# Two-layer decoder with gated recurrence, attention variants, gated FFN and convolution

A Trainium2 kernel in Tile, and a series of changes to it. Each change is traced through the code, then its result is given.

The residual stream stays feature-major in four `hT` tiles until `token_major`, and each projection but the forget gate's streams weight columns from HBM through `raw` tiles that `pump` splits into `hi` and `lo` halves for three matmuls per product. `fm` and `tm` accumulate a projection over its k-tiles in a two-bank `pm` tile and call `step()` after each k-tile, which advances one Python generator in each of two lanes. The generators interleave recurrence, attention, convolution, norms and gating on VectorE, ScalarE, GpSimd and spare TensorE time. Most intermediates share tag `s` of pool `gp` with 32 slots, where a tile takes its slot at its first write and gives it back after its last access. Semaphores derived from the recorded accesses order the engines, and the code's own order is the schedule.

## The inputs

The reference program's inputs, by name, type and shape:

~~~text
x: float32 [1, 256, 2048]
p: float32 [1, 1, 256, 256]
ln_mix_pre: float32 [1, 2048]
w_in: float32 [1, 2048, 7168]
lb_logits: float32 [1, 1024]
hgrn_norm: float32 [1, 1024]
w_out: float32 [1, 2048, 2048]
ln_mix_post: float32 [1, 2048]
ln_ffn_pre: float32 [1, 2048]
w_up: float32 [1, 2048, 11264]
conv_w: float32 [1, 3, 11264]
conv_b: float32 [1, 11264]
w_down: float32 [1, 5632, 2048]
ln_ffn_post: float32 [1, 2048]
w_pe: float32 [1, 256, 2048]
w_pg: float32 [1, 2048, 2048]
mem_2: float32 [1, 256, 2048]
norm_g_2: float32 [1, 2048]
mem_norm_g_2: float32 [1, 2048]
w_in_2: float32 [1, 2048, 6664]
b_f_2: float32 [1, 8]
conv_w_2: float32 [1, 31, 512]
conv_b_2: float32 [1, 512]
conv_ln_g_2: float32 [1, 512]
conv_ln_b_2: float32 [1, 512]
w_conv_pw_2: float32 [1, 512, 512]
w_mem_kv_2: float32 [1, 2048, 1024]
w_out_2: float32 [1, 2048, 2048]
final_g_2: float32 [2048]
~~~

## The kernel

This version passes the check below.

~~~python
from collections import deque
from contextlib import ExitStack
import numpy as np
import concourse.bass as bass
import concourse.tile as tile
from concourse import mybir
from concourse._compat import with_exitstack
F32 = mybir.dt.float32
F32R = mybir.dt.float32r
U32 = mybir.dt.uint32
AF = mybir.ActivationFunctionType
ALU = mybir.AluOpType
AX = mybir.AxisListType
T = 256
D = 2048
DFF = 5632
KT = 16
EPS = 1e-6
SCALE = 128.0 ** -0.5
NEG = -1.0e30
LEVELS = (1, 2, 4, 8, 16, 32, 64)
VECS = [
    ("ln_mix_pre", 16), ("lb_logits", 8), ("hgrn_norm", 8), ("ln_mix_post", 16), ("ln_ffn_pre", 16),
    ("conv_w", 264), ("conv_b", 88), ("ln_ffn_post", 16), ("norm_g_2", 16), ("mem_norm_g_2", 16),
    ("conv_w_2", 124), ("conv_b_2", 4), ("conv_ln_g_2", 4), ("conv_ln_b_2", 4),
]
VOFF = {}
_o = 0
for _n, _w in VECS:
    VOFF[_n] = _o
    _o += _w
NVEC = _o
C_TRI, C_CAUS, C_LNC, C_LV = 0, 128, 256, 640
NCONST = 640 + 64 * len(LEVELS)
def constants():
    c = np.zeros((128, NCONST), np.float32)
    i = np.arange(128)
    c[:, C_TRI:C_TRI + 128] = i[:, None] <= i[None, :]
    c[:, C_CAUS:C_CAUS + 128] = np.where(i[None, :] <= i[:, None], 0.0, NEG)
    t = np.arange(256)
    d = t[:, None] - t[None, :]
    n = (d >= 0) * ((d <= 128) * 1.0 + ((d <= 512) & (d % 4 == 0)) + ((d <= 2048) & (d % 16 == 0)))
    lnc = np.where(n > 0, np.log(np.maximum(n, 1.0)), NEG).astype(np.float32)
    c[:, C_LNC:C_LNC + 128] = lnc[:128, :128]
    c[:, C_LNC + 128:C_LNC + 384] = lnc[128:]
    for n, L in enumerate(LEVELS):
        t = i[i // L % 2 == 1]
        c[:, C_LV + 64 * n:C_LV + 64 * (n + 1)] = (i[:, None] // (2 * L) == t // (2 * L)) & (i[:, None] // L % 2 == 0)
    return c
def selectors():
    c = np.zeros((8, 1024), np.float32)
    for h in range(8):
        c[h, 128 * h:128 * (h + 1)] = 1.0
    return c
@with_exitstack
def body(ctx: ExitStack, tc: tile.TileContext, A: dict, out: bass.AP):
    nc = tc.nc
    pe, dve, act, pool, sp = nc.tensor, nc.vector, nc.scalar, nc.gpsimd, nc.sync
    cp = ctx.enter_context(tc.tile_pool(name="cp", bufs=1))
    rp = ctx.enter_context(tc.tile_pool(name="rp", bufs=3))
    wp = ctx.enter_context(tc.tile_pool(name="wp", bufs=4))
    gp = ctx.enter_context(tc.tile_pool(name="gp", bufs=32))
    qp = ctx.enter_context(tc.tile_pool(name="qp", bufs=6))
    st = ctx.enter_context(tc.tile_pool(name="st", bufs=20))
    pm = ctx.enter_context(tc.tile_pool(name="pm", bufs=2, space=bass.MemoryType.PSUM))
    pb = ctx.enter_context(tc.tile_pool(name="pb", bufs=4, space=bass.MemoryType.PSUM))
    cst = cp.tile([128, NCONST], F32, name="cst")
    vec = cp.tile([128, NVEC], F32, name="vec")
    ones = cp.tile([128, 128], F32, name="ones")
    epst = cp.tile([128, 1], F32, name="epst")
    bft = cp.tile([8, 1], F32, name="bft")
    mkT = cp.tile([128, 4, T], F32, name="mkT")
    mv = cp.tile([128, 2, 512], F32, name="mv")
    ident = cp.tile([128, 128], F32, name="ident")
    wfl = cp.tile([128, KT, 8], F32, name="wfl")
    def V(name, i, n=1):
        return vec[:, VOFF[name] + i:VOFF[name] + i + n]
    def G(name, shape=(128, 4, T), dt=F32):
        return gp.tile(list(shape), dt, tag="s", name=name)
    def Q1(name, n=T):
        return qp.tile([128, n], F32, tag="q", name=name)
    def small(n, name="sm"):
        return st.tile([128, 16], F32, tag="sm", name=name)[:, 0:n]
    def PM(name, shape=(128, 4, T)):
        return pm.tile(list(shape), F32, tag="m", name=name)
    def PB(name, shape):
        return pb.tile(list(shape), F32, tag="b", name=name)
    def bc(ap, n, axis=1):
        return ap.unsqueeze(axis).to_broadcast([ap.shape[0], n, ap.shape[1]] if axis == 1 else [ap.shape[0], ap.shape[1], n])
    def f32(ap):
        return ap.bitcast(F32)
    class Pair:
        def __init__(self, name, shape=(128, 4, T)):
            self.hi, self.lo = G(name + "h", shape, F32R), G(name + "l", shape, F32R)
        def put(self, ix, src):
            act.copy(out=self.hi[ix], in_=src)
            dve.tensor_tensor(out=self.lo[ix], in0=src, in1=f32(self.hi[ix]), op=ALU.subtract)
        def put_scaled(self, ix, src, col):
            act.activation(out=self.hi[ix], in_=src, func=AF.Copy, scale=col)
            dve.scalar_tensor_tensor(out=self.lo[ix], in0=src, scalar=col, in1=f32(self.hi[ix]), op0=ALU.mult, op1=ALU.subtract)
    ALL = slice(None)
    chunks = deque()
    raws = deque()
    pieces = deque()
    def queue_cols(w, k_tiles, c0, order=None, n=512, per=4):
        starts = order if order is not None else range(0, k_tiles, per)
        for k0 in starts:
            nk = min(per, k_tiles - k0)
            chunks.append((w[k0 * 128:(k0 + nk) * 128, c0:c0 + n].rearrange("(k p) f -> p k f", p=128), nk, k0))
    def load(most=3):
        while chunks and len(raws) < most:
            src, nk, k0 = chunks.popleft()
            t = rp.tile([128, nk, 512], F32, tag="raw", name="raw")
            sp.dma_start(out=t, in_=src)
            raws.append([t, nk, k0, 0])
    def pump(ahead=3):
        while len(pieces) < ahead:
            load()
            if not raws:
                return
            t, nk, k0, at = raws[0]
            if len(chunks) + len(raws) <= KT // 4:
                hi, lo = G("lwh", (128, 2, 512), F32R), G("lwl", (128, 2, 512), F32R)
            else:
                hi = wp.tile([128, 2, 512], F32R, tag="hi", name="hi")
                lo = wp.tile([128, 2, 512], F32R, tag="lo", name="lo")
            n = min(2, nk - at)
            src = t[:, at:at + n, :]
            act.copy(out=hi[:, 0:n, :], in_=src)
            dve.tensor_tensor(out=lo[:, 0:n, :], in0=src, in1=f32(hi[:, 0:n, :]), op=ALU.subtract)
            pieces.append((hi, lo, k0 + at, n))
            raws[0][3] += n
            if raws[0][3] == nk:
                raws.popleft()
                load()
    def next_piece():
        pump(1)
        p = pieces.popleft()
        return p
    w_in, w_out, w_up, w_down = (A[n][0] for n in ("w_in", "w_out", "w_up", "w_down"))
    w_pe, w_pg, w_in2, w_pw = (A[n][0] for n in ("w_pe", "w_pg", "w_in_2", "w_conv_pw_2"))
    w_kv, w_out2 = A["w_mem_kv_2"][0], A["w_out_2"][0]
    HF, HQ, HI, HG, AQ, AK, AV = 1024, 0, 2048, 3072, 4096, 5120, 6144
    queue_cols(w_in, 1, HF)
    queue_cols(w_in, 2, HF, (1,))
    queue_cols(w_in, 4, HF, (2,))
    queue_cols(w_in, KT, HF, (4, 8, 12))
    for c in (HQ, HI, HF + 512, HQ + 512, HI + 512, AQ, AK, AV, AQ + 512, AK + 512, AV + 512, HG, HG + 512):
        queue_cols(w_in, KT, c)
    KO = (8, 12, 0, 4)
    for g in range(4):
        queue_cols(w_out, KT, g * 512, KO)
    queue_cols(w_kv, KT, 0)
    queue_cols(w_kv, KT, 512)
    for j in range(11):
        queue_cols(w_up, KT, j * 512)
        queue_cols(w_up, KT, DFF + j * 512)
    for g in range(4):
        queue_cols(w_down, 44, g * 512)
    for g in range(4):
        queue_cols(w_pe, 2, g * 512)
    for g in range(4):
        queue_cols(w_pg, KT, g * 512)
    CA, CB, CG, FQ, FK, FV, FL, FG, MQ, MG = 0, 512, 1024, 1536, 2560, 3584, 4608, 4616, 5640, 6152
    ORDER2 = (CB, CA, FQ, FK, FV, FQ + 512, FK + 512, FV + 512, MQ, FG, FG + 512, MG, CG)
    for c in ORDER2:
        queue_cols(w_in2, KT, c)
    queue_cols(w_pw, 4, 0)
    YO = (4, 8, 12, 0)
    for g in range(4):
        queue_cols(w_out2, KT, g * 512, YO)
    lanes = (deque(), deque())
    def spawn(g, lane=0):
        lanes[lane].append(g)
        return g
    def step():
        for lane in lanes:
            for _ in range(len(lane)):
                g = lane.popleft()
                try:
                    next(g)
                    lane.append(g)
                    break
                except StopIteration:
                    continue
    def until(g, cond):
        while not cond():
            next(g)
    def join(*gs):
        for g in gs:
            while any(g in lane for lane in lanes):
                step()
    def fm(rhs, n_k=KT, need=None):
        ps = PM("fm")
        done = 0
        while done < n_k:
            hi, lo, k0, n = next_piece()
            if need is not None:
                need(k0)
            for kk in range(n):
                k = k0 + kk
                u, i = rhs[k // 4], k % 4
                for f in range(4):
                    fs = slice(f * 128, (f + 1) * 128)
                    pe.matmul(ps[:, f, :], lhsT=hi[:, kk, fs], rhs=u.hi[:, i, :], start=(done == 0 and f % 2 == 0),
                              stop=False, skip_group_check=True)
                    pe.matmul(ps[:, f, :], lhsT=hi[:, kk, fs], rhs=u.lo[:, i, :], start=False, stop=False,
                              skip_group_check=True)
                    pe.matmul(ps[:, f, :], lhsT=lo[:, kk, fs], rhs=u.hi[:, i, :], start=False, stop=(done == n_k - 1),
                              skip_group_check=True)
                done += 1
                if kk == 0:
                    pump()
                step()
        return ps
    def tm(lhs, n_k=KT, need=None):
        ps = PM("tm", (128, 2, 512))
        done = 0
        while done < n_k:
            hi, lo, k0, n = next_piece()
            if need is not None:
                need(k0)
            for kk in range(n):
                k = k0 + kk
                u, i = lhs[k // 4], k % 4
                for t in range(2):
                    ts = slice(t * 128, (t + 1) * 128)
                    pe.matmul(ps[:, t, :], lhsT=u.hi[:, i, ts], rhs=hi[:, kk, :], start=(done == 0), stop=False)
                    pe.matmul(ps[:, t, :], lhsT=u.hi[:, i, ts], rhs=lo[:, kk, :], start=False, stop=False)
                    pe.matmul(ps[:, t, :], lhsT=u.lo[:, i, ts], rhs=hi[:, kk, :], start=False, stop=(done == n_k - 1))
                done += 1
                if kk == 0:
                    pump()
                step()
        return ps
    def rms(ss, n, width, name):
        r = small(width, name)
        act.activation(out=r, in_=ss, func=AF.Sqrt, scale=1.0 / n, bias=epst[:, 0:1])
        dve.reciprocal(out=r, in_=r)
        return r
    def scaled(ps, rb, name):
        z = G(name)
        dve.tensor_tensor(out=z, in0=ps, in1=bc(rb, 4), op=ALU.mult)
        return z
    def token_scaled(ps, r, name):
        z = G(name, (128, 2, 512))
        for t in range(2):
            act.activation(out=z[:, t, :], in_=ps[:, t, :], func=AF.Copy, scale=r[:, t:t + 1])
        return z
    def row_to_col(rb, name):
        r = cp.tile([128, 2], F32, name=name)
        jk = Q1("jk")
        for t in range(2):
            ts = slice(t * 128, (t + 1) * 128)
            dve.tensor_tensor(out=jk[:, ts], in0=rb[:, ts], in1=ident, op=ALU.mult)
            dve.tensor_reduce(out=r[:, t:t + 1], in_=jk[:, ts], axis=AX.X, op=ALU.add)
        return r
    mixT = [None] * 4
    gates, on_t, hst = {}, {}, {}
    def hgrn(hh):
        f, q, v = hst.pop((hh, "f")), hst.pop((hh, "q")), hst.pop((hh, "v"))
        k = G("hk")
        dve.tensor_scalar(out=k, in0=f, scalar1=-1.0, scalar2=1.0, op0=ALU.mult, op1=ALU.add)
        yield
        SD = G("SD", (128, 2, 4, 128))
        SO = G("SO", (128, 4, 128))
        Q = G("hQ")
        dve.tensor_tensor(out=Q, in0=q, in1=f, op=ALU.mult)
        yield
        for b in range(2):
            sl = slice(b * 128, (b + 1) * 128)
            ps = PB("sc", (128, 4, 128))
            for h in range(4):
                pe.matmul(ps[:, h, :], lhsT=k[:, h, sl], rhs=q[:, h, sl], start=True, stop=True)
            yield
            dve.tensor_tensor(out=SD[:, b], in0=ps, in1=bc(ident, 4), op=ALU.mult)
        yield
        tot = f.rearrange("p h t -> p (h t)")
        kf = k.rearrange("p h t -> p (h t)")
        Qf = Q.rearrange("p h t -> p (h t)")
        for n, L in enumerate(LEVELS):
            ps = []
            for b in range(2):
                sl = slice(b * 128, (b + 1) * 128)
                ps.append(PB("sc", (128, 4, 128)))
                for h in range(4):
                    pe.matmul(ps[b][:, h, :], lhsT=k[:, h, sl], rhs=Q[:, h, sl], start=True, stop=True)
            yield
            m = cst[:, C_LV + 64 * n:C_LV + 64 * (n + 1)].bitcast(U32).rearrange("p (n l) -> p n l", l=L)
            m = m.unsqueeze(1).to_broadcast([128, 4, 64 // L, L])
            Qv = Qf.rearrange("p (n a l) -> p n a l", a=2, l=L)[:, :, 1, :]
            kv = kf.rearrange("p (n a l) -> p n a l", a=2, l=L)[:, :, 0, :]
            tv = tot.rearrange("p (n a) -> p n a", a=2)
            t0, t1 = tv[:, :, 0], tv[:, :, 1]
            dve.tensor_tensor(out=Qv, in0=Qv, in1=bc(t0, L, 2), op=ALU.mult)
            yield
            dve.tensor_tensor(out=kv, in0=kv, in1=bc(t1, L, 2), op=ALU.mult)
            if L < 64:
                nt = G("tot", (128, 512 // L))
                dve.tensor_tensor(out=nt, in0=t0, in1=t1, op=ALU.mult)
                tot = nt
            yield
            for b in range(2):
                dve.copy_predicated(out=SD[:, b].rearrange("p h (n a l) -> p h n a l", a=2, l=L)[:, :, :, 1, :], mask=m,
                                    data=ps[b].rearrange("p h (n a l) -> p h n a l", a=2, l=L)[:, :, :, 1, :])
            yield
        ps = PB("sc", (128, 4, 128))
        for h in range(4):
            pe.matmul(ps[:, h, :], lhsT=k[:, h, 0:128], rhs=Q[:, h, 128:256], start=True, stop=True)
        act.copy(out=SO, in_=ps)
        yield
        yield
        ss = small(8, "hss")
        ops = []
        for t in range(2):
            o = PB("o", (128, 4, 128))
            for h in range(4):
                vs = slice(h * 128, (h + 1) * 128)
                if t == 0:
                    pe.matmul(o[:, h, :], lhsT=SD[:, 0, h, :], rhs=v[:, 0, vs], start=True, stop=True)
                else:
                    pe.matmul(o[:, h, :], lhsT=SO[:, h, :], rhs=v[:, 0, vs], start=True, stop=False)
                    pe.matmul(o[:, h, :], lhsT=SD[:, 1, h, :], rhs=v[:, 1, vs], start=False, stop=True)
            ops.append(o)
            yield
            jk = G("junk", (128, 4, 128))
            for h in range(4):
                act.activation(out=jk[:, h, :], in_=o[:, h, :], func=AF.Square, accum_out=ss[:, 4 * t + h:4 * t + h + 1])
                if h % 2:
                    yield
        r = rms(ss, 128, 8, "hr")
        yield
        on = G("on", (128, 2, 4, 128))
        for t in range(2):
            dve.tensor_tensor(out=on[:, t], in0=ops[t], in1=bc(r[:, 4 * t:4 * t + 4], 128, 2), op=ALU.mult)
            yield
        on_t[hh] = on
    def hgrn_out(hh):
        on, sg = on_t.pop(hh), gates.pop(hh)
        mx = Pair("mx")
        mixT[hh] = mx
        for p in range(2):
            ps = PB("ot", (128, 2, T))
            for a in range(2):
                for t in range(2):
                    pe.transpose(out=ps[:, a, t * 128:(t + 1) * 128], in_=on[:, t, 2 * p + a, :], identity=ident)
            yield
            for a in range(2):
                h = 2 * p + a
                dve.scalar_tensor_tensor(out=sg[:, h, :], in0=ps[:, a, :], scalar=V("hgrn_norm", 4 * hh + h),
                                         in1=sg[:, h, :], op0=ALU.mult, op1=ALU.mult)
            yield
            mx.put((ALL, slice(2 * p, 2 * p + 2), ALL), sg[:, 2 * p:2 * p + 2, :])
            yield
    def attend(qT, kT, v, score, dst, full=False):
        P0 = G("P0")
        P1 = G("P1") if full else G("P1", (128, 4, 128))
        units = [(0, 0, 4)] if not full else [(0, 0, 2), (0, 2, 2)]
        units += [(1, 0, 2), (1, 2, 2)]
        for t, h0, n in units:
            w = 128 if (t == 0 and not full) else 256
            ps = PB("as", (128, n, w))
            z = G("az", (128, n, w))
            evac = score(ps, z, qT, kT, t, h0, n, w)
            yield
            evac()
            nm, sm = small(n, "nm"), small(n, "sm")
            dve.tensor_reduce(out=nm, in_=z, axis=AX.X, op=ALU.max, negate=True)
            yield
            for h in range(n):
                act.activation(out=z[:, h, :], in_=z[:, h, :], func=AF.Exp, bias=nm[:, h:h + 1], accum_out=sm[:, h:h + 1])
            yield
            dve.reciprocal(out=sm, in_=sm)
            dve.tensor_tensor(out=z, in0=z, in1=bc(sm, w, 2), op=ALU.mult)
            yield
            yield
            ts = slice(t * 128, (t + 1) * 128)
            nb = w // 128
            tp = PB("at", (128, n, nb, 128))
            for h in range(n):
                for b in range(nb):
                    pe.transpose(out=tp[:, h, b, :], in_=z[:, h, b * 128:(b + 1) * 128], identity=ident)
            yield
            act.copy(out=P0[:, h0:h0 + n, ts], in_=tp[:, :, 0, :])
            if nb == 2:
                act.copy(out=P1[:, h0:h0 + n, ts] if full else P1[:, h0:h0 + n, :], in_=tp[:, :, 1, :])
        yield
        for p in range(2):
            o = PB("ao", (128, 2, T))
            for a in range(2):
                h = 2 * p + a
                vs = slice(h * 128, (h + 1) * 128)
                pe.matmul(o[:, a, :], lhsT=v[:, 0, vs], rhs=P0[:, h, :], start=True, stop=False)
                if full:
                    pe.matmul(o[:, a, :], lhsT=v[:, 1, vs], rhs=P1[:, h, :], start=False, stop=True)
                else:
                    pe.matmul(o[:, a, 128:256], lhsT=v[:, 1, vs], rhs=P1[:, h, :], start=False, stop=True)
            yield
            dst(o, p)
    def qk(ps, qT, kT, t, h0, n, w, extra=None):
        for a in range(n):
            pe.matmul(ps[:, a, :], lhsT=qT[:, h0 + a, t * 128:(t + 1) * 128], rhs=kT[:, h0 + a, 0:w],
                      start=True, stop=(extra is None))
            if extra is not None:
                extra(ps[:, a, :], h0 + a, w)
    def dil_score(ps, z, qT, kT, t, h0, n, w):
        qk(ps, qT, kT, t, h0, n, w)
        m = cst[:, C_LNC:C_LNC + 128] if t == 0 else cst[:, C_LNC + 128:C_LNC + 384]
        return lambda: dve.scalar_tensor_tensor(out=z, in0=ps, scalar=SCALE, in1=bc(m, n), op0=ALU.mult, op1=ALU.add)
    def mem_score(ps, z, qT, kT, t, h0, n, w):
        qk(ps, qT, kT, t, h0, n, w)
        return lambda: act.activation(out=z, in_=ps, func=AF.Copy, scale=SCALE)
    def evac_group(ps, M, ss, g, add=False):
        if len(M) <= g:
            M.append(G("M", (128, 2, 512)))
        for t in range(2):
            o = M[g][:, t, :]
            if add:
                dve.tensor_tensor(out=o, in0=ps[:, t, :], in1=o, op=ALU.add)
                jk = G("junk", (128, 512))
                act.activation(out=jk, in_=o, func=AF.Square, accum_out=ss[:, 4 * t + g:4 * t + g + 1])
            else:
                dve.tensor_copy(out=o, in_=ps[:, t, :])
                act.activation(out=ps[:, t, :], in_=o, func=AF.Square, accum_out=ss[:, 4 * t + g:4 * t + g + 1])
    def rms_b(ps, n, name):
        r = Q1(name)
        act.activation(out=r, in_=ps, func=AF.Sqrt, scale=1.0 / n, bias=epst[:, 0:1])
        dve.reciprocal(out=r, in_=r)
        return r
    def boundary(M, ss, post, hT, after, slack=0):
        s2 = small(2, "bs")
        dve.tensor_reduce(out=s2, in_=ss.rearrange("p (t g) -> p t g", g=4), axis=AX.X, op=ALU.add)
        r = rms(s2, D, 2, "br")
        def scale(c):
            dve.tensor_scalar(out=M[c][:, 0, :], in0=M[c][:, 0, :], scalar1=r[:, 0:1], scalar2=None, op0=ALU.mult)
            act.activation(out=M[c][:, 1, :], in_=M[c][:, 1, :], func=AF.Copy, scale=r[:, 1:2])
        def products(c, b):
            ps = PB("bd", (128, 2, T))
            for a in range(2):
                cs = slice((2 * b + a) * 128, (2 * b + a + 1) * 128)
                for t in range(2):
                    pe.transpose(out=ps[:, a, t * 128:(t + 1) * 128], in_=M[c][:, t, cs], identity=ident)
            return ps
        scale(0)
        for _ in range(3 + slack):
            yield
        for c in range(4):
            for b in range(2):
                ps = products(c, b)
                if b == 0 and c < 3:
                    scale(c + 1)
                yield
                for a in range(2):
                    i = 2 * b + a
                    h = hT[c][:, i, :]
                    dve.scalar_tensor_tensor(out=h, in0=ps[:, a, :], scalar=V(post, 4 * c + i), in1=h, op0=ALU.mult, op1=ALU.add)
                for _ in range(slack):
                    yield
                after(c, b)
                if slack:
                    yield
    def squares(src, have, done):
        tot = None
        for j in range(4):
            while len(have) <= j:
                yield
            sq = G("sq")
            pool.tensor_tensor(out=sq, in0=src[j], in1=src[j], op=ALU.mult)
            if tot is not None:
                pool.tensor_tensor(out=tot, in0=tot, in1=sq, op=ALU.add)
            else:
                tot = sq
            yield
            yield
        pool.tensor_tensor(out=tot[:, 0:2, :], in0=tot[:, 0:2, :], in1=tot[:, 2:4, :], op=ALU.add)
        for _ in range(5):
            yield
        acc = PB("acc", (128, T))
        for a in range(2):
            pe.matmul(acc, lhsT=ones, rhs=tot[:, a, :], start=(a == 0), stop=(a == 1))
        done.append(rms_b(acc, D, "rb"))
    with tc.manual_schedule():
        hT = [G(f"hT{j}") for j in range(4)]
        uT = [Pair(f"uT{j}") for j in range(4)]
        xv = A["xT"]
        load(1)
        sp.dma_start(out=hT[0][:, 0:1, :], in_=xv[:, 0:1, :])
        act.dma_start(out=vec, in_=A["vecs"])
        load(2)
        sp.dma_start(out=hT[0][:, 1:4, :], in_=xv[:, 1:4, :])
        load(3)
        for c in range(1, 4):
            sp.dma_start(out=hT[c], in_=xv[:, 4 * c:4 * c + 4, :])
        dve.memset(ones, 1.0)
        dve.memset(epst, EPS)
        act.copy(out=epst, in_=epst)
        act.dma_start(out=ident, in_=A["ident"])
        act.dma_start(out=wfl, in_=A["w_fl"])
        act.dma_start(out=cst, in_=A["consts"])
        act.dma_start(out=bft, in_=A["b_f_2"])
        ready = []
        def start():
            for k in range(KT):
                uT[k // 4].put_scaled((ALL, k % 4, ALL), hT[k // 4][:, k % 4, :], V("ln_mix_pre", k))
                ready.append(k)
                yield
        rbs = []
        g = spawn(start())
        until(g, lambda: ready)
        pump(2)
        ps = fm(uT, need=lambda k0: until(g, lambda: len(ready) > min(k0 + 1, 15)))
        sqg = spawn(squares(hT, ready, rbs))
        ps2 = fm(uT)
        join(sqg)
        rb1 = rbs[0]
        r1 = row_to_col(rb1, "r1")
        lbe = small(16, "lbe")
        lg = V("lb_logits", 0, 8)
        lb, omlb = cp.tile([128, 8], F32, name="lb"), cp.tile([128, 8], F32, name="omlb")
        dve.tensor_tensor(out=lbe[:, 0:8], in0=lg, in1=lg, op=ALU.subtract)
        act.activation(out=lbe[:, 0:8], in_=lbe[:, 0:8], func=AF.Exp)
        dve.reciprocal(out=lbe[:, 8:16], in_=lbe[:, 0:8])
        dve.tensor_tensor(out=lbe[:, 8:16], in0=lbe[:, 8:16], in1=lbe[:, 0:8], op=ALU.mult)
        dve.tensor_tensor(out=lb, in0=lbe[:, 8:16], in1=lbe[:, 8:16], op=ALU.subtract)
        dve.tensor_scalar(out=omlb, in0=lb, scalar1=-1.0, scalar2=1.0, op0=ALU.mult, op1=ALU.add)
        hg = []
        for hh in range(2):
            z = scaled(fm(uT) if hh else ps, rb1, "hf")
            act.activation(out=z, in_=z, func=AF.Sigmoid)
            for h in range(4):
                c = 4 * hh + h
                dve.tensor_scalar(out=z[:, h, :], in0=z[:, h, :], scalar1=omlb[:, c:c + 1], scalar2=lb[:, c:c + 1],
                                  op0=ALU.mult, op1=ALU.add)
            hst[hh, "f"] = z
            z = scaled(fm(uT) if hh else ps2, rb1, "hq")
            ps = ps2 = None
            act.activation(out=z, in_=z, func=AF.Silu)
            hst[hh, "q"] = z
            hst[hh, "v"] = token_scaled(tm(uT), r1, "hv")
            join(*hg)
            hg.append(spawn(hgrn(hh)))
        def dst1(i):
            def dst(o, p):
                if mixT[i] is None:
                    mixT[i] = Pair("mx")
                mixT[i].put((ALL, slice(2 * p, 2 * p + 2), ALL), o)
            return dst
        at = []
        for hh in range(2):
            qT = scaled(fm(uT), rb1, "aq")
            kT = scaled(fm(uT), rb1, "ak")
            v = token_scaled(tm(uT), r1, "av")
            join(*hg, *at)
            at.append(spawn(attend(qT, kT, v, dil_score, dst1(2 + hh))))
            del qT, kT, v
        og = []
        for hh in range(2):
            z = scaled(fm(uT), rb1, "hg")
            act.activation(out=z, in_=z, func=AF.Silu)
            gates[hh] = z
            og.append(spawn(hgrn_out(hh)))
        del uT, z
        mem = {}
        def memory():
            m_t = [G("memt") for _ in range(4)]
            for c in range(4):
                pool.dma_start(out=m_t[c], in_=A["memT"][:, 4 * c:4 * c + 4, :])
            mT = []
            yield
            have, done = [], []
            sq = spawn(squares(m_t, have, done), 1)
            for c in range(4):
                mT.append(Pair("mT"))
                for i in range(4):
                    mT[c].put_scaled((ALL, i, ALL), m_t[c][:, i, :], V("mem_norm_g_2", 4 * c + i))
                    yield
                    yield
                have.append(c)
            mem["T"] = mT
            while not done:
                yield
            mem["rb"] = done[0]
            mem["r"] = row_to_col(done[0], "rm")
        def mixed_need(k0):
            if k0 // 4 >= 2:
                join(at[k0 // 4 - 2])
            else:
                join(og[k0 // 4])
        M = []
        ss = small(8, "mss")
        for g in range(4):
            evac_group(tm(mixT, need=mixed_need), M, ss, g)
            if g == 0:
                mg = spawn(memory())
        del mixT
        join(mg)
        uT = [None] * 4
        ready = []
        def after_b(c, b):
            if b == 0:
                uT[c] = Pair("uT")
            for i in (2 * b, 2 * b + 1):
                uT[c].put_scaled((ALL, i, ALL), hT[c][:, i, :], V("ln_ffn_pre", 4 * c + i))
            if b:
                ready.append(c)
        g = spawn(boundary(M, ss, "ln_mix_post", hT, after_b, 1))
        rbs = []
        step()
        sqg = spawn(squares(hT, ready, rbs), 1)
        dve.tensor_tensor(out=mkT, in0=fm(mem["T"]), in1=bc(mem["rb"], 4), op=ALU.mult)
        ps = tm(mem["T"])
        for t in range(2):
            act.activation(out=mv[:, t, :], in_=ps[:, t, :], func=AF.Copy, scale=mem["r"][:, t:t + 1])
        join(g)
        del M, ps
        mem.clear()
        gT = []
        def up(s, half, j, br):
            y = G("upc")
            for f in range(4):
                c = 44 * half + 4 * j + f
                act.activation(out=y[:, f, :], in_=s[:, f, :], func=AF.Identity, scale=V("conv_w", 176 + c),
                               bias=V("conv_b", c))
                yield
                dve.scalar_tensor_tensor(out=y[:, f, 1:], in0=s[:, f, 0:T - 1], scalar=V("conv_w", 88 + c),
                                         in1=y[:, f, 1:], op0=ALU.mult, op1=ALU.add)
                dve.scalar_tensor_tensor(out=y[:, f, 2:], in0=s[:, f, 0:T - 2], scalar=V("conv_w", c),
                                         in1=y[:, f, 2:], op0=ALU.mult, op1=ALU.add)
                yield
            if half == 0:
                act.activation(out=y, in_=y, func=AF.Gelu_apprx_tanh)
                br.append(y)
            else:
                yield
                dve.tensor_tensor(out=br[0], in0=br[0], in1=y, op=ALU.mult)
                gT.append(br[0])
        ug = None
        for j in range(11):
            br = []
            for half in range(2):
                ps = fm(uT)
                join(sqg)
                s = scaled(ps, rbs[0], "up")
                if ug is not None:
                    join(ug)
                ug = spawn(up(s, half, j, br))
                del s
        del uT, br
        pp = {}
        def embed():
            p_t = G("p", (128, 2, T))
            pool.dma_start(out=p_t, in_=A["pT"])
            for _ in range(8):
                yield
            pp["T"] = Pair("pT", (128, 2, T))
            pp["T"].put((ALL, ALL, ALL), p_t)
        pairs = []
        def split():
            for j in range(11):
                if j == 10:
                    join(ug)
                q = Pair("gp")
                for b in range(2):
                    q.put((ALL, slice(2 * b, 2 * b + 2), ALL), gT[j][:, 2 * b:2 * b + 2, :])
                    if b:
                        pairs.append(q)
                        gT[j] = None
                    yield
        sg = spawn(split())
        M = []
        ss = small(8, "yss")
        for g in range(4):
            if g == 2:
                eg = spawn(embed())
            evac_group(tm(pairs, 44, lambda k0: until(sg, lambda: len(pairs) > k0 // 4)), M, ss, g)
        join(eg)
        pairs = None
        hP = [None] * 4
        ready = []
        def after_c(c, b):
            if b == 0:
                hP[c] = Pair("hP")
            hP[c].put((ALL, slice(2 * b, 2 * b + 2), ALL), hT[c][:, 2 * b:2 * b + 2, :])
            if b:
                ready.append(c)
        g = boundary(M, ss, "ln_ffn_post", hT, after_c)
        next(g)
        peT = []
        for j in range(4):
            t = G("peT")
            act.copy(out=t, in_=fm([pp["T"]], n_k=2))
            peT.append(t)
            if j == 0:
                spawn(g)
        pp.clear()
        del M, t
        uT = [None] * 4
        u3 = []
        def embedded(ps, j):
            sg = G("sg")
            uT[j] = Pair("uT")
            for b in range(2):
                bs = slice(2 * b, 2 * b + 2)
                act.activation(out=sg[:, bs, :], in_=ps[:, bs, :], func=AF.Sigmoid)
                dve.tensor_tensor(out=sg[:, bs, :], in0=sg[:, bs, :], in1=peT[j][:, bs, :], op=ALU.mult)
                dve.tensor_tensor(out=hT[j][:, bs, :], in0=sg[:, bs, :], in1=hT[j][:, bs, :], op=ALU.add)
                yield
                for i in (2 * b, 2 * b + 1):
                    uT[j].put_scaled((ALL, i, ALL), hT[j][:, i, :], V("norm_g_2", 4 * j + i))
                yield
            u3.append(j)
        rbs = []
        for j in range(4):
            ps = fm(hP, need=lambda k0: until(g, lambda: len(ready) > k0 // 4))
            hg3 = spawn(embedded(ps, j))
            if j == 0:
                sqg = spawn(squares(hT, u3, rbs), 1)
        yT = [None] * 4
        ps = fm(uT, need=lambda k0: until(hg3, lambda: len(u3) > k0 // 4))
        del hP, peT
        ps2 = fm(uT)
        join(sqg)
        rb3 = rbs[0]
        r3 = row_to_col(rb3, "r3")
        cb = scaled(ps, rb3, "cb")
        act.activation(out=cb, in_=cb, func=AF.Sigmoid)
        cu = scaled(ps2, rb3, "ca")
        dve.tensor_tensor(out=cu, in0=cu, in1=cb, op=ALU.mult)
        del cb, ps, ps2
        h3t = []
        def token_major():
            for c in range(4):
                t = G("h3t", (128, 2, 512))
                for k in range(2):
                    ps = PB("h3p", (128, 512))
                    for i in range(4):
                        pe.transpose(out=ps[:, i * 128:(i + 1) * 128], in_=hT[c][:, i, k * 128:(k + 1) * 128], identity=ident)
                    yield
                    act.copy(out=t[:, k, :], in_=ps)
                h3t.append(t)
                hT[c] = None
                yield
        def conv():
            c = G("conv")
            for f in range(4):
                for tap in range(30, -1, -1):
                    sh = 30 - tap
                    w = V("conv_w_2", 4 * tap + f)
                    if sh == 0:
                        dve.tensor_scalar(out=c[:, f, :], in0=cu[:, f, :], scalar1=w, scalar2=V("conv_b_2", f),
                                          op0=ALU.mult, op1=ALU.add)
                    else:
                        dve.scalar_tensor_tensor(out=c[:, f, sh:], in0=cu[:, f, 0:T - sh], scalar=w, in1=c[:, f, sh:],
                                                 op0=ALU.mult, op1=ALU.add)
                    yield
            mu = PB("mu", (128, T))
            for f in range(4):
                pe.matmul(mu, lhsT=ones, rhs=c[:, f, :], start=(f == 0), stop=(f == 3))
            yield
            mus = Q1("mus")
            act.activation(out=mus, in_=mu, func=AF.Copy, scale=1.0 / 512)
            yield
            dve.tensor_tensor(out=c, in0=c, in1=bc(mus, 4), op=ALU.subtract)
            sq = G("csq")
            pool.tensor_tensor(out=sq, in0=c, in1=c, op=ALU.mult)
            yield
            yield
            yield
            vr = PB("vr", (128, T))
            for f in range(4):
                pe.matmul(vr, lhsT=ones, rhs=sq[:, f, :], start=(f == 0), stop=(f == 3))
            yield
            r = rms_b(vr, 512, "cr")
            yield
            yield
            dve.tensor_tensor(out=c, in0=c, in1=bc(r, 4), op=ALU.mult)
            yield
            for f in range(4):
                act.activation(out=c[:, f, :], in_=c[:, f, :], func=AF.Silu, scale=V("conv_ln_g_2", f),
                               bias=V("conv_ln_b_2", f))
                if f % 2:
                    yield
            hst["conv"] = Pair("cP")
            for b in range(2):
                bs = slice(2 * b, 2 * b + 2)
                hst["conv"].put((ALL, bs, ALL), c[:, bs, :])
                yield
        cg = spawn(conv(), 1)
        tg = spawn(token_major())
        sel = G("sel", (8, 1024))
        pool.dma_start(out=sel, in_=A["sel"])
        nbias = {}
        def forget():
            wl = Pair("wfl", (128, KT, 8))
            wl.put((ALL, ALL, ALL), wfl)
            s8 = G("selr", (8, 1024), F32R)
            act.copy(out=s8, in_=sel)
            yield
            yield
            ps = PB("fl", (8, T))
            for k in range(KT):
                u, i = uT[k // 4], k % 4
                pe.matmul(ps, lhsT=wl.hi[:, k, :], rhs=u.hi[:, i, :], start=(k == 0), stop=False)
                pe.matmul(ps, lhsT=wl.hi[:, k, :], rhs=u.lo[:, i, :], start=False, stop=False)
                pe.matmul(ps, lhsT=wl.lo[:, k, :], rhs=u.hi[:, i, :], start=False, stop=(k == KT - 1))
                if k % 4 == 3:
                    yield
            lz, le = Q1("lz")[0:8, :], Q1("le")[0:8, :]
            dve.tensor_tensor(out=lz, in0=ps, in1=rb3[0:8, :], op=ALU.mult)
            dve.tensor_scalar(out=lz, in0=lz, scalar1=bft[:, 0:1], scalar2=None, op0=ALU.add)
            act.activation(out=le, in_=lz, func=AF.Abs)
            act.activation(out=le, in_=le, func=AF.Exp, scale=-1.0)
            act.activation(out=le, in_=le, func=AF.Ln, bias=1.0)
            yield
            dve.tensor_scalar(out=lz, in0=lz, scalar1=-1.0, scalar2=0.0, op0=ALU.mult, op1=ALU.max)
            dve.tensor_tensor(out=lz, in0=lz, in1=le, op=ALU.add)
            yield
            for n in range(8):
                L = 1 << n
                v = lz.rearrange("p (n a l) -> p n a l", a=2, l=L)
                dve.tensor_tensor(out=v[:, :, 1, :], in0=v[:, :, 1, :], in1=bc(v[:, :, 0, L - 1], L, 2), op=ALU.add)
                if n % 4 == 3:
                    yield
            c = Pair("nc", (8, T))
            c.put((ALL, ALL), lz)
            yield
            yield
            caus = cst[:, C_CAUS:C_CAUS + 128]
            for hh in range(2):
                b0, b1 = G("nb0", (128, 4, 128)), G("nb1")
                for p in range(2):
                    ps = PB("nb", (128, 2, T))
                    for a in range(2):
                        h = 4 * hh + 2 * p + a
                        for part in (c.hi, c.lo):
                            pe.matmul(ps[:, a, :], lhsT=s8[:, 128 * h:128 * (h + 1)], rhs=part, start=(part is c.hi),
                                      stop=(part is c.lo))
                    yield
                    hs = slice(2 * p, 2 * p + 2)
                    act.copy(out=b1[:, hs, 0:128], in_=ps[:, :, 0:128])
                    dve.tensor_tensor(out=b0[:, hs, :], in0=ps[:, :, 0:128], in1=bc(caus, 2), op=ALU.add)
                    dve.tensor_tensor(out=b1[:, hs, 128:256], in0=ps[:, :, 128:256], in1=bc(caus, 2), op=ALU.add)
                    yield
                nbias[hh] = (b0, b1)
        fg = spawn(forget())
        def fox_score(hh):
            def score(ps, z, qT, kT, t, h0, n, w):
                qk(ps, qT, kT, t, h0, n, w)
                b = nbias[hh][t][:, h0:h0 + n, :]
                return lambda: dve.tensor_tensor(out=z, in0=ps, in1=b, op=ALU.add)
            return score
        of = {}
        def dst2(key):
            def dst(o, p):
                if key not in of:
                    of[key] = G("of")
                act.copy(out=of[key][:, 2 * p:2 * p + 2, :], in_=o)
            return dst
        at = []
        for hh in range(2):
            ps = fm(uT)
            qT = G("fq")
            dve.scalar_tensor_tensor(out=qT, in0=ps, scalar=SCALE, in1=bc(rb3, 4), op0=ALU.mult, op1=ALU.mult)
            kT = scaled(fm(uT), rb3, "fk")
            v = token_scaled(tm(uT), r3, "fv")
            join(fg, *at)
            at.append(spawn(attend(qT, kT, v, fox_score(hh), dst2(hh))))
        del qT, kT, v
        mq = scaled(fm(uT), rb3, "mq")
        join(at[0])
        at.append(spawn(attend(mq, mkT, mv, mem_score, dst2("mem"), full=True)))
        del mq
        def gate(ps, key, i):
            z = scaled(ps, rb3, "gz")
            act.activation(out=z, in_=z, func=AF.Silu)
            yield
            o = of.pop(key)
            yT[i] = Pair("yT")
            for b in range(2):
                bs = slice(2 * b, 2 * b + 2)
                dve.tensor_tensor(out=z[:, bs, :], in0=z[:, bs, :], in1=o[:, bs, :], op=ALU.mult)
                yT[i].put((ALL, bs, ALL), z[:, bs, :])
                yield
        yg = {}
        join(tg)
        for key, i in ((0, 1), (1, 2), ("mem", 3)):
            ps = fm(uT)
            join(at[i - 1])
            yg[i] = spawn(gate(ps, key, i))
        zc = scaled(fm(uT), rb3, "cg")
        act.activation(out=zc, in_=zc, func=AF.Silu)
        join(cg)
        ps = fm([hst.pop("conv")], n_k=4)
        dve.tensor_tensor(out=zc, in0=ps, in1=zc, op=ALU.mult)
        def conv_out(z):
            yT[0] = Pair("yT")
            yield
            for b in range(2):
                bs = slice(2 * b, 2 * b + 2)
                yT[0].put((ALL, bs, ALL), z[:, bs, :])
                yield
        yg[0] = spawn(conv_out(zc))
        del zc, cu, sel
        del uT
        gf = [G("gf", (128, 1024)) for _ in range(2)]
        for hf in range(2):
            pool.dma_start(out=gf[hf], in_=A["final_g_2"][hf * 1024:(hf + 1) * 1024].partition_broadcast(128))
        ss = small(8, "oss")
        def evac_out(ps, g, t):
            o = h3t[g][:, t, :]
            dve.tensor_tensor(out=o, in0=ps[:, t, :], in1=o, op=ALU.add)
            act.activation(out=ps[:, t, :], in_=o, func=AF.Square, accum_out=ss[:, 4 * t + g:4 * t + g + 1])
            dve.tensor_tensor(out=o, in0=o, in1=gf[g // 2][:, (g % 2) * 512:(g % 2 + 1) * 512], op=ALU.mult)
        def finish(t):
            s1 = small(1, "fs")
            dve.tensor_reduce(out=s1, in_=ss[:, 4 * t:4 * t + 4], axis=AX.X, op=ALU.add)
            r = rms(s1, D, 1, "fr")
            for g in range(4):
                o = h3t[g][:, t, :]
                if g % 2:
                    act.activation(out=o, in_=o, func=AF.Copy, scale=r[:, 0:1])
                else:
                    dve.tensor_scalar(out=o, in0=o, scalar1=r[:, 0:1], scalar2=None, op0=ALU.mult)
                sp.dma_start(out=out[0, t * 128:(t + 1) * 128, g * 512:(g + 1) * 512], in_=o)
        for g in range(3):
            ps = tm(yT, need=lambda k0: join(yg[k0 // 4]))
            for t in range(2):
                evac_out(ps, g, t)
        ps = PM("tm", (128, 2, 512))
        last = []
        for t in range(2):
            ts = slice(t * 128, (t + 1) * 128)
            for n in range(KT // 2):
                if t == 0:
                    last.append(next_piece())
                hi, lo, k0, _ = last[n]
                for kk in range(2):
                    u, i = yT[(k0 + kk) // 4], (k0 + kk) % 4
                    pe.matmul(ps[:, t, :], lhsT=u.hi[:, i, ts], rhs=hi[:, kk, :], start=(n + kk == 0), stop=False)
                    pe.matmul(ps[:, t, :], lhsT=u.hi[:, i, ts], rhs=lo[:, kk, :], start=False, stop=False)
                    pe.matmul(ps[:, t, :], lhsT=u.lo[:, i, ts], rhs=hi[:, kk, :], start=False, stop=(n == 7 and kk == 1))
                pump()
            evac_out(ps, 3, t)
            finish(t)
_INS = ["w_in", "w_out", "w_up", "w_down", "w_pe", "w_pg", "w_in_2", "b_f_2", "w_conv_pw_2",
        "w_mem_kv_2", "w_out_2", "final_g_2"]
def kernel(**inputs):
    import concourse.bacc as _bacc
    from concourse.bass_utils import run_bass_kernel_spmd as _run
    nc = _bacc.Bacc("TRN2", target_bir_lowering=False, num_devices=1)
    data = {n: np.ascontiguousarray(inputs[n]) for n in _INS}
    data["b_f_2"] = data["b_f_2"].reshape(8, 1)
    data["vecs"] = np.ascontiguousarray(
        np.concatenate([np.asarray(inputs[n]).reshape(-1, 128) for n, _ in VECS], axis=0).T)
    for n, src in (("xT", "x"), ("memT", "mem_2"), ("pT", "p")):
        a = np.asarray(inputs[src]).reshape(T, -1)
        data[n] = np.ascontiguousarray(a.T.reshape(-1, 128, T).transpose(1, 0, 2))
    data["consts"] = constants()
    data["sel"] = selectors()
    data["ident"] = np.eye(128, dtype=np.float32)
    fl = data["w_in_2"][0, :, 4608:4616]
    data["w_fl"] = np.ascontiguousarray(fl.reshape(KT, 128, 8).transpose(1, 0, 2))
    arrays, A = {}, {}
    for n, a in data.items():
        arrays[f"in_{n}"] = a
        A[n] = nc.dram_tensor(f"in_{n}", a.shape, mybir.dt.from_np(a.dtype), kind="ExternalInput").ap()
    out = nc.dram_tensor("out_0", (1, T, D), F32, kind="ExternalOutput").ap()
    with tile.TileContext(nc) as tc:
        body(tc, A, out)
    r = _run(nc, [arrays], core_ids=[0])
    return r.results[0]["out_0"]
~~~

## The check

Each version is built for the chip and then run in the instruction-level simulator with its race detector on. The run must end, and the outputs must be finite and agree with the reference within bounds. A version can fail by a data race (a PSUM bank conflict among them), a semaphore race, a deadlock, NaN or inf, wrong values, a read of memory that it has not written, or a refusal by the build. The simulator fills memory that was never written with NaN and refuses most reads of bytes that still belong to an earlier tile. Tile gives a tile its slot at its first write; tiles of one tag take their slots in the order in which the code first writes them, while other ready work may be reordered; a deadlock over slots is found when the kernel is built.

## Change 1, to the kernel above

This one passes the check and is taken as given; some later changes start from it.

~~~diff
--- before.py
+++ after.py
@@ -509,7 +509,7 @@
         until(g, lambda: ready)
         pump(2)
         ps = fm(uT, need=lambda k0: until(g, lambda: len(ready) > min(k0 + 1, 15)))
-        sqg = spawn(squares(hT, ready, rbs))
+        sqg = spawn(squares(hT, ready, rbs), 1)
         ps2 = fm(uT)
         join(sqg)
         rb1 = rbs[0]
~~~

## Change 2, to the kernel above

~~~diff
--- before.py
+++ after.py
@@ -59,7 +59,7 @@
     cp = ctx.enter_context(tc.tile_pool(name="cp", bufs=1))
     rp = ctx.enter_context(tc.tile_pool(name="rp", bufs=3))
     wp = ctx.enter_context(tc.tile_pool(name="wp", bufs=4))
-    gp = ctx.enter_context(tc.tile_pool(name="gp", bufs=32))
+    gp = ctx.enter_context(tc.tile_pool(name="gp", bufs=30))
     qp = ctx.enter_context(tc.tile_pool(name="qp", bufs=6))
     st = ctx.enter_context(tc.tile_pool(name="st", bufs=20))
     pm = ctx.enter_context(tc.tile_pool(name="pm", bufs=2, space=bass.MemoryType.PSUM))
@@ -459,6 +459,8 @@
                 after(c, b)
                 if slack:
                     yield
+    def new_M(name):
+        return [G(name, (128, 2, 512)) for _ in range(4)]
     def squares(src, have, done):
         tot = None
         for j in range(4):
@@ -586,7 +588,7 @@
                 join(at[k0 // 4 - 2])
             else:
                 join(og[k0 // 4])
-        M = []
+        M = new_M("mixed")
         ss = small(8, "mss")
         for g in range(4):
             evac_group(tm(mixT, need=mixed_need), M, ss, g)
@@ -667,7 +669,7 @@
                         gT[j] = None
                     yield
         sg = spawn(split())
-        M = []
+        M = new_M("y")
         ss = small(8, "yss")
         for g in range(4):
             if g == 2:
~~~

The change cuts the `gp` pool from 32 to 30 buffers and creates all four `M` tiles up front through `new_M`, for both the mixer and the FFN output. Two things are to be checked: whether the tiles of tag `s` that are live together never need more than 30 slots, and whether each `M[g]` still takes its slot in an order that lets earlier tiles be released.

The `tm` of `g == 0` already needs all 11 entries of `pairs`, and each `Pair("gp")` holds 2 tiles of tag `s`: 22. `hT` adds 4, the two `M` tiles written by `g == 2` add 2, and `p_t` adds 1: 29. On its ninth advance `embed` calls `pp["T"].put((ALL, ALL, ALL), p_t)`. The `hi` copy takes slot 30, and the `lo` subtraction needs a 31st.

`new_M` takes no slot by itself. `M[2]` takes one at `dve.tensor_copy(out=o, in_=ps[:, t, :])`, after this `tm`, so the order of `M` is not what breaks.

`p_t` and the `hi` tile are read by the waiting subtraction; `hT` and `M` are read later by `boundary`. The 22 pair tiles are read until the `tm` of `g == 3` ends. By the ninth `step()`, `pump` has split weights up to k-tile 15. The split for k-tile 16 stands behind the waiting subtraction on VectorE, whose queue the Trainium skill's PSUM page calls strict FIFO. Its matmuls lack `lo`, no pair tile is released, and the circle closes.

Verdict: it deadlocks.

Result: the version deadlocked.

~~~text
DeadlockException: Deadlock detected!
Tile pTl_11190 (needed by I-11192, InstTensorTensor from kernel.py::97) is waiting for a slot of tag 's' of pool 'gp' (bufs=30); all of that tag's slots are held by gph_10269, gph_10295, gph_10338, gph_10381, gph_10424, gph_10466, gph_10489, gph_10513, gph_10535, gph_10559, gph_10581, gpl_10270, gpl_10296, gpl_10339, gpl_10382, gpl_10425, gpl_10467, gpl_10490, gpl_10514, gpl_10536, gpl_10560, gpl_10582, hT0_90, hT1_91, hT2_92, hT3_93, pTh_11189, p_11119, y_10263, y_10264.
Tile raw_11225 (needed by I-11226, InstDMACopy from kernel.py::114) is waiting for a slot of tag 'raw' (without tag= or offset=, a tile's tag is its name) of pool 'rp' (bufs=3); all of that tag's slots are held by raw_11117, raw_11153, raw_11187.
[cut]
~~~

## Change 3, to the kernel above

~~~diff
--- before.py
+++ after.py
@@ -411,8 +411,6 @@
         qk(ps, qT, kT, t, h0, n, w)
         return lambda: act.activation(out=z, in_=ps, func=AF.Copy, scale=SCALE)
     def evac_group(ps, M, ss, g, add=False):
-        if len(M) <= g:
-            M.append(G("M", (128, 2, 512)))
         for t in range(2):
             o = M[g][:, t, :]
             if add:
@@ -459,6 +457,8 @@
                 after(c, b)
                 if slack:
                     yield
+    def new_M(name):
+        return [G(name, (128, 2, 512)) for _ in range(4)]
     def squares(src, have, done):
         tot = None
         for j in range(4):
@@ -586,7 +586,7 @@
                 join(at[k0 // 4 - 2])
             else:
                 join(og[k0 // 4])
-        M = []
+        M = new_M("mixed")
         ss = small(8, "mss")
         for g in range(4):
             evac_group(tm(mixT, need=mixed_need), M, ss, g)
@@ -667,7 +667,7 @@
                         gT[j] = None
                     yield
         sg = spawn(split())
-        M = []
+        M = new_M("y")
         ss = small(8, "yss")
         for g in range(4):
             if g == 2:
~~~

The change removes the on-demand append from `evac_group` and has `new_M` create the four `M` tiles before each of the two loops that fill them. Two things are to be checked: whether every call of `evac_group` finds a distinct, unwritten `M[g]` in its list, and whether the tiles of tag `s` fit the 32 slots of `gp` with `M` created ahead of the tiles made inside the loops.

`evac_group` is called in two loops, each over `g` from 0 to 3, and each loop has its own list: `new_M("mixed")` and, after `del M, ps`, `new_M("y")`. Both lists hold four separate tiles. With `add` left False, the first access to `M[g]` is `dve.tensor_copy(out=o, in_=ps[:, t, :])`, which writes half `t`; the two values of `t` cover the tile before `boundary` reads it. Every index finds a tile that nothing has written.

A tile takes its slot at that first write, so calling `new_M` early claims no slot. In the mixer loop the live set is at most `hT` 4, `mixT` 8, `M` 4, `memt` 4, `mT` 8 and 2 in `squares`: 30.

In the down projection, `embed` meets `hT` 4, the pairs 22, `M` 2, `p_t` 1 and its own pair 2: 31. `p_t` is last read there, before `M[2]` is written. With all four `M` tiles the sum is 4 + 22 + 4 + 2 = 32, which the pool holds.

Verdict: it passes the check.

Result: the version passed the check.

## Change 4, on top of change 1

~~~diff
--- before.py
+++ after.py
@@ -59,7 +59,7 @@
     cp = ctx.enter_context(tc.tile_pool(name="cp", bufs=1))
     rp = ctx.enter_context(tc.tile_pool(name="rp", bufs=3))
     wp = ctx.enter_context(tc.tile_pool(name="wp", bufs=4))
-    gp = ctx.enter_context(tc.tile_pool(name="gp", bufs=32))
+    gp = ctx.enter_context(tc.tile_pool(name="gp", bufs=30))
     qp = ctx.enter_context(tc.tile_pool(name="qp", bufs=6))
     st = ctx.enter_context(tc.tile_pool(name="st", bufs=20))
     pm = ctx.enter_context(tc.tile_pool(name="pm", bufs=2, space=bass.MemoryType.PSUM))
@@ -107,9 +107,13 @@
         for k0 in starts:
             nk = min(per, k_tiles - k0)
             chunks.append((w[k0 * 128:(k0 + nk) * 128, c0:c0 + n].rearrange("(k p) f -> p k f", p=128), nk, k0))
-    def load(most=3):
-        while chunks and len(raws) < most:
-            src, nk, k0 = chunks.popleft()
+    def load():
+        while chunks and len(raws) < 3:
+            c = chunks.popleft()
+            if callable(c):
+                c()
+                continue
+            src, nk, k0 = c
             t = rp.tile([128, nk, 512], F32, tag="raw", name="raw")
             sp.dma_start(out=t, in_=src)
             raws.append([t, nk, k0, 0])
@@ -141,10 +145,23 @@
     w_pe, w_pg, w_in2, w_pw = (A[n][0] for n in ("w_pe", "w_pg", "w_in_2", "w_conv_pw_2"))
     w_kv, w_out2 = A["w_mem_kv_2"][0], A["w_out_2"][0]
     HF, HQ, HI, HG, AQ, AK, AV = 1024, 0, 2048, 3072, 4096, 5120, 6144
-    queue_cols(w_in, 1, HF)
-    queue_cols(w_in, 2, HF, (1,))
-    queue_cols(w_in, 4, HF, (2,))
-    queue_cols(w_in, KT, HF, (4, 8, 12))
+    hT = [G(f"hT{j}") for j in range(4)]
+    def load_x(a, b):
+        chunks.append(lambda: sp.dma_start(out=hT[a // 4][:, a % 4:a % 4 + b - a, :], in_=A["xT"][:, a:b, :]))
+    def load_const(t, name):
+        chunks.append(lambda: sp.dma_start(out=t, in_=A[name]))
+    for a, b in ((0, 1), (1, 2), (2, 4), (4, 8), (8, 12), (12, 16)):
+        if a < 4:
+            queue_cols(w_in, b, HF, (a,))
+            load_x(a, b)
+        else:
+            load_x(a, b)
+            queue_cols(w_in, b, HF, (a,))
+    load_const(ident, "ident")
+    chunks.append(lambda: sp.dma_start(out=vec[:, 16:], in_=A["vecs"][:, 16:]))
+    load_const(cst, "consts")
+    load_const(wfl, "w_fl")
+    load_const(bft, "b_f_2")
     for c in (HQ, HI, HF + 512, HQ + 512, HI + 512, AQ, AK, AV, AQ + 512, AK + 512, AV + 512, HG, HG + 512):
         queue_cols(w_in, KT, c)
     KO = (8, 12, 0, 4)
@@ -162,7 +179,7 @@
     for g in range(4):
         queue_cols(w_pg, KT, g * 512)
     CA, CB, CG, FQ, FK, FV, FL, FG, MQ, MG = 0, 512, 1024, 1536, 2560, 3584, 4608, 4616, 5640, 6152
-    ORDER2 = (CB, CA, FQ, FK, FV, FQ + 512, FK + 512, FV + 512, MQ, FG, FG + 512, MG, CG)
+    ORDER2 = (CB, CA, FQ, FK, FV, FQ + 512, FK + 512, FV + 512, MQ, FG, CG, FG + 512, MG)
     for c in ORDER2:
         queue_cols(w_in2, KT, c)
     queue_cols(w_pw, 4, 0)
@@ -480,17 +497,9 @@
             pe.matmul(acc, lhsT=ones, rhs=tot[:, a, :], start=(a == 0), stop=(a == 1))
         done.append(rms_b(acc, D, "rb"))
     with tc.manual_schedule():
-        hT = [G(f"hT{j}") for j in range(4)]
+        act.dma_start(out=vec[:, 0:16], in_=A["vecs"][:, 0:16])
+        load()
         uT = [Pair(f"uT{j}") for j in range(4)]
-        xv = A["xT"]
-        load(1)
-        sp.dma_start(out=hT[0][:, 0:1, :], in_=xv[:, 0:1, :])
-        act.dma_start(out=vec, in_=A["vecs"])
-        load(2)
-        sp.dma_start(out=hT[0][:, 1:4, :], in_=xv[:, 1:4, :])
-        load(3)
-        for c in range(1, 4):
-            sp.dma_start(out=hT[c], in_=xv[:, 4 * c:4 * c + 4, :])
         dve.memset(ones, 1.0)
         dve.memset(epst, EPS)
         act.copy(out=epst, in_=epst)
@@ -884,11 +893,12 @@
         yg = {}
         join(tg)
         for key, i in ((0, 1), (1, 2), ("mem", 3)):
+            if i == 2:
+                zc = scaled(fm(uT), rb3, "cg")
+                act.activation(out=zc, in_=zc, func=AF.Silu)
             ps = fm(uT)
             join(at[i - 1])
             yg[i] = spawn(gate(ps, key, i))
-        zc = scaled(fm(uT), rb3, "cg")
-        act.activation(out=zc, in_=zc, func=AF.Silu)
         join(cg)
         ps = fm([hst.pop("conv")], n_k=4)
         dve.tensor_tensor(out=zc, in0=ps, in1=zc, op=ALU.mult)
~~~

The change cuts `gp` to 30 buffers, queues input and constant loads as callables in `chunks` beside the existing `act` loads of the constants, and moves the `CG` projection earlier. Two things are to be checked: whether the tiles of tag `s`, `zc` included, fit 30 slots at every point, and whether both writes of `ident`, `wfl`, `cst` and `bft` are ordered against each other and their readers.

At `g == 2` of the down projection `split` has finished, and its 11 `Pair("gp")` objects hold 22 slots of tag `s`. `hT` holds 4, `M[0]` and `M[1]` hold 2, and `p_t` holds 1. `embed`, on its ninth advance, runs `pp["T"].put((ALL, ALL, ALL), p_t)`: the `hi` copy is tile 30, and the `lo` subtraction asks for slot 31. `zc` is written long after this point.

That subtraction is itself the reader that would release `p_t`. `hT` and `M` wait for `boundary`, and the pairs wait for the matmuls up to the end of `g == 3`. `pump` has split weights only up to k-tile 15, and the `lo` split of k-tile 16 is queued behind the subtraction on VectorE, a strict FIFO. TensorE stops at k-tile 16 and no pair tile is released.

`ident`, `wfl`, `cst` and `bft` are written by `act` first and by the `chunks` callables second, from the same source. `tile.TileContext` records both writes, and readers come later. The slot circle alone deadlocks the build.

Verdict: it deadlocks.

Result: the version deadlocked.

~~~text
DeadlockException: Deadlock detected!
Tile pTl_11194 (needed by I-11196, InstTensorTensor from kernel.py::97) is waiting for a slot of tag 's' of pool 'gp' (bufs=30); all of that tag's slots are held by M_10725, M_11105, gph_10271, gph_10297, gph_10340, gph_10383, gph_10426, gph_10468, gph_10491, gph_10515, gph_10537, gph_10561, gph_10583, gpl_10272, gpl_10298, gpl_10341, gpl_10384, gpl_10427, gpl_10469, gpl_10492, gpl_10516, gpl_10538, gpl_10562, gpl_10584, hT0_88, hT1_89, hT2_90, hT3_91, pTh_11193, p_11123.
Tile raw_11229 (needed by I-11230, InstDMACopy from kernel.py::118) is waiting for a slot of tag 'raw' (without tag= or offset=, a tile's tag is its name) of pool 'rp' (bufs=3); all of that tag's slots are held by raw_11121, raw_11157, raw_11191.
[cut]
~~~

## Change 5, on top of change 1

~~~diff
--- before.py
+++ after.py
@@ -107,9 +107,13 @@
         for k0 in starts:
             nk = min(per, k_tiles - k0)
             chunks.append((w[k0 * 128:(k0 + nk) * 128, c0:c0 + n].rearrange("(k p) f -> p k f", p=128), nk, k0))
-    def load(most=3):
-        while chunks and len(raws) < most:
-            src, nk, k0 = chunks.popleft()
+    def load():
+        while chunks and len(raws) < 3:
+            c = chunks.popleft()
+            if callable(c):
+                c()
+                continue
+            src, nk, k0 = c
             t = rp.tile([128, nk, 512], F32, tag="raw", name="raw")
             sp.dma_start(out=t, in_=src)
             raws.append([t, nk, k0, 0])
@@ -141,10 +145,23 @@
     w_pe, w_pg, w_in2, w_pw = (A[n][0] for n in ("w_pe", "w_pg", "w_in_2", "w_conv_pw_2"))
     w_kv, w_out2 = A["w_mem_kv_2"][0], A["w_out_2"][0]
     HF, HQ, HI, HG, AQ, AK, AV = 1024, 0, 2048, 3072, 4096, 5120, 6144
-    queue_cols(w_in, 1, HF)
-    queue_cols(w_in, 2, HF, (1,))
-    queue_cols(w_in, 4, HF, (2,))
-    queue_cols(w_in, KT, HF, (4, 8, 12))
+    hT = [G(f"hT{j}") for j in range(4)]
+    def load_x(a, b):
+        chunks.append(lambda: sp.dma_start(out=hT[a // 4][:, a % 4:a % 4 + b - a, :], in_=A["xT"][:, a:b, :]))
+    def load_const(t, name):
+        chunks.append(lambda: sp.dma_start(out=t, in_=A[name]))
+    for a, b in ((0, 1), (1, 2), (2, 4), (4, 8), (8, 12), (12, 16)):
+        if a < 4:
+            queue_cols(w_in, b, HF, (a,))
+            load_x(a, b)
+        else:
+            load_x(a, b)
+            queue_cols(w_in, b, HF, (a,))
+    load_const(ident, "ident")
+    chunks.append(lambda: sp.dma_start(out=vec[:, 16:], in_=A["vecs"][:, 16:]))
+    load_const(cst, "consts")
+    load_const(wfl, "w_fl")
+    load_const(bft, "b_f_2")
     for c in (HQ, HI, HF + 512, HQ + 512, HI + 512, AQ, AK, AV, AQ + 512, AK + 512, AV + 512, HG, HG + 512):
         queue_cols(w_in, KT, c)
     KO = (8, 12, 0, 4)
@@ -162,7 +179,7 @@
     for g in range(4):
         queue_cols(w_pg, KT, g * 512)
     CA, CB, CG, FQ, FK, FV, FL, FG, MQ, MG = 0, 512, 1024, 1536, 2560, 3584, 4608, 4616, 5640, 6152
-    ORDER2 = (CB, CA, FQ, FK, FV, FQ + 512, FK + 512, FV + 512, MQ, FG, FG + 512, MG, CG)
+    ORDER2 = (CB, CA, FQ, FK, FV, FQ + 512, FK + 512, FV + 512, MQ, FG, CG, FG + 512, MG)
     for c in ORDER2:
         queue_cols(w_in2, KT, c)
     queue_cols(w_pw, 4, 0)
@@ -480,24 +497,12 @@
             pe.matmul(acc, lhsT=ones, rhs=tot[:, a, :], start=(a == 0), stop=(a == 1))
         done.append(rms_b(acc, D, "rb"))
     with tc.manual_schedule():
-        hT = [G(f"hT{j}") for j in range(4)]
+        act.dma_start(out=vec[:, 0:16], in_=A["vecs"][:, 0:16])
+        load()
         uT = [Pair(f"uT{j}") for j in range(4)]
-        xv = A["xT"]
-        load(1)
-        sp.dma_start(out=hT[0][:, 0:1, :], in_=xv[:, 0:1, :])
-        act.dma_start(out=vec, in_=A["vecs"])
-        load(2)
-        sp.dma_start(out=hT[0][:, 1:4, :], in_=xv[:, 1:4, :])
-        load(3)
-        for c in range(1, 4):
-            sp.dma_start(out=hT[c], in_=xv[:, 4 * c:4 * c + 4, :])
         dve.memset(ones, 1.0)
         dve.memset(epst, EPS)
         act.copy(out=epst, in_=epst)
-        act.dma_start(out=ident, in_=A["ident"])
-        act.dma_start(out=wfl, in_=A["w_fl"])
-        act.dma_start(out=cst, in_=A["consts"])
-        act.dma_start(out=bft, in_=A["b_f_2"])
         ready = []
         def start():
             for k in range(KT):
@@ -884,11 +889,12 @@
         yg = {}
         join(tg)
         for key, i in ((0, 1), (1, 2), ("mem", 3)):
+            if i == 2:
+                zc = scaled(fm(uT), rb3, "cg")
+                act.activation(out=zc, in_=zc, func=AF.Silu)
             ps = fm(uT)
             join(at[i - 1])
             yg[i] = spawn(gate(ps, key, i))
-        zc = scaled(fm(uT), rb3, "cg")
-        act.activation(out=zc, in_=zc, func=AF.Silu)
         join(cg)
         ps = fm([hst.pop("conv")], n_k=4)
         dve.tensor_tensor(out=zc, in0=ps, in1=zc, op=ALU.mult)
~~~

The change issues the `hT` loads, the constants and most of `vec` from callables in `chunks`, drops the `act` loads of the constants, and moves the `CG` projection earlier. Two things are to be checked: whether `load` runs each callable before the code's first read of the tile it fills, and whether the new `ORDER2` matches the `fm` calls while the longer-lived `zc` fits in `gp`.

The first `load()` pops until `raws` holds 3: the weights of k-tiles 0, 1 and 2–3, with the `hT` loads of k-tiles 0 and 1 between them. `start` scales only those two before the first `step()`. `pump(2)` retires two raws and runs the callables for k-tiles 2 to 11; the first `pump()` in `fm`, ahead of that `step()`, runs the one for 12 to 15. The second `pump()` there runs the five constant callables. `vec[:, 0:16]` serves `ln_mix_pre`, and `ident` is first read in `row_to_col`, after two whole `fm` calls.

After `mq` the calls consume `FG`, `CG`, `FG + 512`, `MG`, the order of `ORDER2`. By the write of `zc`, nine projections have made 144 steps; `conv` ends at its 138th advance and the first `gate` has ended. `nbias`, `sel` and `cu` have had their last reads. Live are at most `h3t` 4, `uT` 8, the conv pair 2, `of[1]` 1, `yT[1]` 2 and the memory attention's 4: 21. `zc` is at most the 22nd of 32, and the attention's 4 return before the next `gate`.

Verdict: it passes the check.

Result: the version passed the check.

## Change 6, on top of change 5

~~~diff
--- before.py
+++ after.py
@@ -503,6 +503,10 @@
         dve.memset(ones, 1.0)
         dve.memset(epst, EPS)
         act.copy(out=epst, in_=epst)
+        act.dma_start(out=ident, in_=A["ident"])
+        act.dma_start(out=wfl, in_=A["w_fl"])
+        act.dma_start(out=cst, in_=A["consts"])
+        act.dma_start(out=bft, in_=A["b_f_2"])
         ready = []
         def start():
             for k in range(KT):
~~~

The change adds four `act.dma_start` loads of `ident`, `wfl`, `cst` and `bft` near the start, while the `load_const` callables in `chunks` still load the same tiles. Two things are to be checked: whether the two writes of each tile are ordered against each other and every reader, and whether any wait this puts on the `sp` queue still lets the following `raw` loads proceed.

`act.dma_start(out=ident, in_=A["ident"])` and its three companions are issued before `g = spawn(start())`. The initial `load()` stops once `raws` holds 3, so the `load_const` callables run in the second `pump()` of the first `fm`. Each tile therefore gets its `act` write first and its `sp` write second, from the same source. `tile.TileContext` records the write after write, so the `sp` load waits for the `act` load. `row_to_col`, `hgrn` and `forget` read these tiles after both writes in the code, and wait for the second.

The Trainium skill's DMA page places a DMA's semaphore wait on the issuing sequencer, so `sp` holds the next `raw` load, that of `HQ`, until the `act` loads land. Ahead of them on `act` stand the load of `vec[:, 0:16]` and `act.copy(out=epst, in_=epst)`, which needs only `dve.memset(epst, EPS)`. None of these needs a `raw` tile or a later `sp` instruction. The weights up to k-tile 15 are already issued ahead of the wait, so it ends and the `raw` loads follow.

Verdict: it passes the check.

Result: the version passed the check.
